# A change to a kernel

A Trainium2 kernel in Tile. Each change is traced through the code before it is run; then its result is given, and at the end why.

## The inputs

From the reference program:

~~~python
D_MODEL = 1024
BATCH = 1
SEQ = 512
DEPTH = 2
HEAD_DIM = 64
SWA_Q_HEADS = 8
SWA_KV_HEADS = 2
SWA_G = SWA_Q_HEADS // SWA_KV_HEADS
DSA_Q_HEADS = 8
DSA_KV_HEADS = 1
DSA_G = DSA_Q_HEADS // DSA_KV_HEADS
IDX_HEADS = 8
IDX_DIM = 32
TOPK_MAX = 256
WINDOW = 128
BLOCK = 128
ROPE_THETA = 10000.0
PLE_DIM = 256
MIX_WIDTH = (SWA_Q_HEADS + DSA_Q_HEADS) * HEAD_DIM
D_FF = -(-(8 * D_MODEL) // (3 * 256)) * 256
DN_ALPHA = (2 * DEPTH) ** 0.25
DN_BETA = (8 * DEPTH) ** -0.25
LN_EPS = 1e-5
NEG = -1e30
IN_SIZES = (SWA_Q_HEADS * HEAD_DIM, SWA_KV_HEADS * HEAD_DIM, SWA_KV_HEADS * HEAD_DIM,
            DSA_Q_HEADS * HEAD_DIM, DSA_KV_HEADS * HEAD_DIM, DSA_KV_HEADS * HEAD_DIM,
            IDX_HEADS * IDX_DIM, IDX_DIM, IDX_HEADS)
IN_COLS = sum(IN_SIZES)
kernel_name = "hymba_swa_sink_dsa_deepnorm_ple"
_drawn_inputs = setup_inputs
def setup_inputs(seed: int = 0) -> dict:
    key = jax.random.key(seed)
    ks = jax.random.split(key, 20)
    nrm = lambda k, shape, scale: jax.random.normal(k, shape, jnp.float32) * scale
    L = DEPTH
    offs = jax.random.randint(ks[2], (BATCH, 1), 0, 1024)
    positions = (offs + jnp.arange(SEQ)[None, :]).astype(jnp.int32)
    return {
        "x": nrm(ks[0], (BATCH, SEQ, D_MODEL), 1.0),
        "p": nrm(ks[1], (DEPTH, BATCH, SEQ, PLE_DIM), 1.0),
        "positions": positions,
        "ln_in_g": 1.0 + nrm(ks[3], (D_MODEL,), 0.02),
        "ln_in_b": nrm(ks[4], (D_MODEL,), 0.02),
        "w_in": nrm(ks[5], (L, D_MODEL, IN_COLS), D_MODEL ** -0.5),
        "attn_sinks": nrm(ks[6], (L, SWA_Q_HEADS), 0.5),
        "idx_k_g": 1.0 + nrm(ks[7], (L, IDX_DIM), 0.02),
        "idx_k_b": nrm(ks[8], (L, IDX_DIM), 0.02),
        "w_o": nrm(ks[9], (L, MIX_WIDTH, D_MODEL), DN_BETA * MIX_WIDTH ** -0.5),
        "ln1_g": 1.0 + nrm(ks[10], (L, D_MODEL), 0.02),
        "ln1_b": nrm(ks[11], (L, D_MODEL), 0.02),
        "w_gu": nrm(ks[12], (L, D_MODEL, 2 * D_FF), D_MODEL ** -0.5),
        "w_down": nrm(ks[13], (L, D_FF, D_MODEL), DN_BETA * D_FF ** -0.5),
        "w_pg": nrm(ks[14], (L, D_MODEL, D_MODEL), D_MODEL ** -0.5),
        "w_pp": nrm(ks[15], (L, PLE_DIM, D_MODEL), DN_BETA * PLE_DIM ** -0.5),
        "ln2_g": 1.0 + nrm(ks[16], (L, D_MODEL), 0.02),
        "ln2_b": nrm(ks[17], (L, D_MODEL), 0.02),
    }
def setup_inputs(seed=0):
    import zlib
    import numpy as np
    out = dict(_drawn_inputs(seed))
    spreads = {}
    factors = {'ln_in_g': 2.79, 'attn_sinks': 22.689, 'idx_k_g': 8.0, 'idx_k_b': 8.0, 'ln_in_b': 2.898}
    for name, (base, spread) in spreads.items():
        noise = np.random.default_rng([zlib.crc32(name.encode()), seed]).standard_normal(out[name].shape)
        drawn = base * np.exp(spread * noise) if base else spread * noise
        out[name] = __import__('jax').numpy.asarray(drawn.astype(out[name].dtype))
    for name, factor in factors.items():
        out[name] = (out[name] * factor).astype(out[name].dtype)
    return out
~~~

## The kernel

This version passes the check below.

~~~python
import math
from contextlib import ExitStack
import numpy as np
import concourse.bass as bass
import concourse.tile as tile
from concourse import mybir
from concourse._compat import with_exitstack
F32 = mybir.dt.float32
F32R = mybir.dt.float32r
I32 = mybir.dt.int32
AF = mybir.ActivationFunctionType
OP = mybir.AluOpType
L = 2
S = 512
D = 1024
NT = S // 128
KT = D // 128
HD = 64
NH = 8
IH = 8
ID = 32
TOPK = 128
FF = 2816
PD = 256
EPS = 1e-5
ALPHA = (2 * L) ** 0.25
NEG = -1e30
TAKEN = -3e38
THETA = 10000.0
QA, KA, QB, KB, QI, NIN = 0, 512, 768, 1280, 1408, 1704
NSLOT, NTMP = 28, 12
D_GI, D_K, D_Q, AHEAD = 9.0, 8.0, 10.0, 2
IDX_PACE, NSTART, R_MAIN, R_TOP = 1.5, 2, 0.75, 0.001
LAG, FILL = dict(a=1, b=2), {2: 6, 5: -2}
QS = [("a", 0), ("a", 1), ("b", 0), ("b", 1)]
class Order:
    def __init__(self):
        self.now = 0.0
        self.held = []
    def later(self, delay, fn):
        self.held.append((self.now + delay, fn))
    def tick(self, cost):
        self.now += cost
        while self.held and self.held[0][0] <= self.now:
            self.held.pop(0)[1]()
    def flush(self):
        while self.held:
            self.held.pop(0)[1]()
    def run(self, *streams):
        live = [[0.0, n, g, r] for n, (g, r) in enumerate(streams)]
        while live:
            live.sort(key=lambda e: e[:2])
            for e in live:
                try:
                    c = next(e[2])
                except StopIteration:
                    live.remove(e)
                    break
                if c is not None:
                    c, pace = c if isinstance(c, tuple) else (c, c)
                    e[0] += pace / e[3]
                    self.tick(c)
                    break
            else:
                assert self.held, "every stream waits"
                self.held.pop(0)[1]()
@with_exitstack
def hybrid_kernel(ctx: ExitStack, tc: tile.TileContext, x, p, positions, ln_in_g, ln_in_b, w_in,
                  attn_sinks, idx_k_g, idx_k_b, w_o, ln1_g, ln1_b, w_gu, w_down, w_pg, w_pp,
                  ln2_g, ln2_b, inv_freq, out):
    nc = tc.nc
    PE, V, A, G, SP = nc.tensor, nc.vector, nc.scalar, nc.gpsimd, nc.sync
    const = ctx.enter_context(tc.tile_pool(name="const", bufs=1))
    wst = ctx.enter_context(tc.tile_pool(name="wst", bufs=3))
    wsp = ctx.enter_context(tc.tile_pool(name="wsp", bufs=5))
    slots = ctx.enter_context(tc.tile_pool(name="slots", bufs=NSLOT))
    tmp = ctx.enter_context(tc.tile_pool(name="tmp", bufs=NTMP))
    small = ctx.enter_context(tc.tile_pool(name="small", bufs=4))
    psum = ctx.enter_context(tc.tile_pool(name="psum", bufs=1, space=bass.MemoryType.PSUM))
    order = Order()
    def bank(tag, bufs, dt=F32):
        return psum.tile([128, 512], dt, name="bank", tag="bank", bufs=8)
    def acc():
        return bank("acc", 4)
    def slot(dt=F32R):
        return slots.tile([128, 512], dt, name="slot", tag="slot")
    def t2k(dt=F32):
        return tmp.tile([128, 512], dt, name="t2k", tag="t2k")
    def sm(n, name):
        return small.tile([128, n], F32, name=name, tag=name)
    def bcast_row(dst, src_ap, off, n):
        return SP.dma_start(dst, bass.AP(tensor=src_ap.tensor, offset=src_ap.offset + off, ap=[[0, 128], [1, n]]))
    posi = const.tile([128, NT], I32, name="posi")
    invf = const.tile([128, 48], F32, name="invf")
    posf = const.tile([128, NT], F32, name="posf")
    sink = const.tile([128, L, NH], F32, name="sink")
    nsink = const.tile([128, L, NH], F32, name="nsink")
    ikg = const.tile([128, L, ID], F32, name="ikg")
    ikb = const.tile([128, L, ID], F32, name="ikb")
    fh = const.tile([128, KT, S], F32R, name="fh")
    fl = const.tile([128, KT, S], F32R, name="fl")
    xt = []
    for t in range(NT):
        xt.append(const.tile([128, D], F32, name=f"x{t}"))
    idf = const.tile([128, 128], F32, name="idf")
    idr = const.tile([128, 128], F32R, name="idr")
    def load_x(t):
        for c in (slice(0, 512), slice(512, D)) if t == 0 else (slice(0, D),):
            SP.dma_start(xt[t][:, c], x[0, t * 128:(t + 1) * 128, c])
    gb4 = t2k()
    for i, row in enumerate((ln_in_g, ln_in_b)):
        SP.dma_start(gb4[2 * i:2 * i + 2], bass.AP(tensor=row.tensor, offset=row.offset, ap=[[512, 2], [1, 512]]))
    load_x(0)
    A.dma_start(posi, bass.AP(tensor=positions.tensor, offset=positions.offset, ap=[[1, 128], [128, NT]]))
    A.dma_start(invf, bass.AP(tensor=inv_freq.tensor, offset=inv_freq.offset, ap=[[0, 128], [1, 48]]))
    gb = {}
    def load_gb(key, g_ap, b_ap, off):
        g_t = const.tile([128, D], F32, name="lng", tag="lng")
        b_t = const.tile([128, D], F32, name="lnb", tag="lnb")
        for dst, src in ((g_t, g_ap), (b_t, b_ap)):
            tc.keep_in_program_order(bcast_row(dst, src, off, D))
        gb[key] = (g_t, b_t)
    wq = []
    def plan(a, *cols, extra=False):
        wq.append((a, cols, extra))
    def rows(w, k, a, c0, c1):
        return w[k * 128:(k + a) * 128, c0:c1]
    def plan_down(w, f):
        wq.append(("raw", w, f))
        for name in ("11", "t1", "21", "t2", "22", "t3", "t4"):
            wq.append(("op", name, name == "t4"))
    GROUPS = ((0, 1), (2, 3), (4, 5), (6, 7), (8, 9), (10,))
    for l in range(L):
        for k, a in ((0, 3), (3, 3), (6, 2)):
            plan(a, rows(w_in[l], k, a, QI, NIN))
        for k in range(0, KT, 2):
            plan(2, rows(w_in[l], k, 2, KA, KA + 256), rows(w_in[l], k, 2, KB, KB + 128))
        for c in (QA, QA + 256, QB, QB + 256):
            for k in range(0, KT, 4):
                plan(4, rows(w_in[l], k, 4, c, c + 256))
        for k0 in (0, 4):
            for h in range(2):
                for k in range(k0, k0 + 4, 2):
                    plan(2, rows(w_o[l], k, 2, h * 512, (h + 1) * 512))
        for fs in GROUPS:
            for f in fs:
                for c in (f * 256, FF + f * 256):
                    for k in range(0, KT, 4):
                        plan(4, rows(w_gu[l], k, 4, c, c + 256))
            if len(fs) == 2:
                plan_down(w_down[l], fs[0])
            else:
                for h in range(2):
                    plan(2, rows(w_down[l], 2 * fs[0], 2, h * 512, (h + 1) * 512))
        for h in range(2):
            for k in range(0, KT, 2):
                plan(2, rows(w_pg[l], k, 2, h * 512, (h + 1) * 512), extra=h == 1)
            plan(2, rows(w_pp[l], 0, 2, h * 512, (h + 1) * 512), extra=h == 1)
    wst_live, w_live = {}, {}
    W_AHEAD, ST_AHEAD = 5, 3
    X_AT = {1: 1, 3: 2, 4: 3}
    wpos = dict(dma=0, split=0, use=0, room=W_AHEAD)
    quarter = {}
    def w_dma(i):
        if wq[i][0] == "op":
            return
        if wq[i][0] == "raw":
            _, w, f = wq[i]
            for q in ("11", "12", "21", "22"):
                h = int(q[1]) - 1
                quarter[q] = [slot(F32) for _ in range(2)]
                for j in range(2):
                    r = (2 * (f + j) + int(q[0]) - 1) * 128
                    SP.dma_start(quarter[q][j], w[r:r + 128, h * 512:(h + 1) * 512])
            return
        a, cols, _ = wq[i]
        n = sum(ap.shape[1] for ap in cols)
        st = wst.tile([128, 1024], F32, name="wst", tag="wst")
        sv = st[:, :a * n].rearrange("p (a n) -> p a n", a=a)
        o = 0
        for ap in cols:
            SP.dma_start(sv[:, :, o:o + ap.shape[1]], ap.rearrange("(a p) n -> p a n", p=128))
            o += ap.shape[1]
        wst_live[i] = st
        if i in X_AT:
            load_x(X_AT[i])
    def w_split(i):
        if wq[i][0] == "raw":
            return
        if wq[i][0] == "op":
            src = quarter[wq[i][1]]
            wpos["room"] -= 1
            w = wsp.tile([128, 2, 1024], F32R, name="wsp", tag="wsp")
            w = w.rearrange("p s (a n) -> p s a n", a=2)
            for j in range(2):
                A.copy(w[:, 0, j], src[j])
                G.tensor_tensor(w[:, 1, j], src[j], w[:, 0, j], OP.subtract)
            if wq[i][1] == "11":
                quarter["t4"] = src
            if wq[i][1] == "t1":
                with tc.issue_after(quarter["after"]):
                    for t4, b, t2 in zip(quarter["t4"], quarter["21"], quarter["t2"]):
                        V.tensor_tensor(t4, b, t2, OP.subtract)
            w_live[i] = [[w[:, r, j] for j in range(2)] for r in range(2)]
            return
        a, cols, extra = wq[i]
        n = sum(ap.shape[1] for ap in cols)
        st = wst_live.pop(i)
        if extra:
            w = [[slot()[:, :n] for _ in range(a)] for _ in range(2)]
            for k in range(a):
                A.copy(w[0][k], st[:, k * n:(k + 1) * n])
                V.tensor_tensor(w[1][k], st[:, k * n:(k + 1) * n], w[0][k], OP.subtract)
            w_live[i] = w
        else:
            wpos["room"] -= 1
            w = wsp.tile([128, 2, 1024], F32R, name="wsp", tag="wsp")
            A.copy(w[:, 0, :a * n], st[:, :a * n])
            G.tensor_tensor(w[:, 1, :a * n], st[:, :a * n], w[:, 0, :a * n], OP.subtract)
            w = w[:, :, :a * n].rearrange("p s (a n) -> p s a n", a=a)
            w_live[i] = [[w[:, r, k] for k in range(a)] for r in range(2)]
    def w_sums(after):
        q = quarter
        q["after"] = after
        q["t1"], q["t2"] = ([t2k() for _ in range(2)] for _ in range(2))
        with tc.issue_after(after):
            for j in range(2):
                V.tensor_tensor(q["t1"][j], q["12"][j], q["11"][j], OP.subtract)
                V.tensor_tensor(q["t2"][j], q["22"][j], q["t1"][j], OP.subtract)
                V.tensor_tensor(q["12"][j], q["22"][j], q["12"][j], OP.subtract)
        q["t3"] = q["12"]
    def w_pump():
        while True:
            go = False
            staged = sum(e[0] != "op" for e in wq[wpos["split"]:wpos["dma"]])
            if wpos["dma"] < len(wq) and staged < ST_AHEAD:
                w_dma(wpos["dma"])
                wpos["dma"] += 1
                go = True
            i = wpos["split"]
            if i < wpos["dma"] and (wpos["room"] or wq[i][0] == "raw" or wq[i][2] is True and wq[i][0] != "op"):
                w_split(i)
                wpos["split"] += 1
                go = True
            if not go:
                return
    def w_take():
        i = wpos["use"]
        if wq[i][0] == "raw":
            i += 1
        wpos["use"] = i + 1
        assert i in w_live, (i, wpos)
        return w_live.pop(i)
    def w_rel():
        wpos["room"] += 1
        w_pump()
    def mm3(o, sh, sl, mh, ml, start, stop, again=False):
        PE.matmul(o, sh, mh, start=start, stop=False, skip_group_check=again)
        PE.matmul(o, sh, ml, start=False, stop=False, skip_group_check=again)
        PE.matmul(o, sl, mh, start=False, stop=stop, skip_group_check=again)
    jp = const.tile([128, 128], I32, name="jp")
    G.iota(jp, pattern=[[1, 128]], base=0, channel_multiplier=-1)
    V.tensor_scalar(idf, jp, 0.0, None, op0=OP.is_equal)
    V.tensor_copy(idr, idf)
    causal = const.tile([128, S], F32, name="causal")
    G.memset(causal[:, :S - 128], 0.0)
    V.tensor_scalar(causal[:, S - 128:], jp, 0.0, NEG, op0=OP.is_gt, op1=OP.mult)
    win = const.tile([128, 256], F32, name="win")
    V.tensor_scalar(win[:, :128], jp, 0.0, NEG, op0=OP.is_le, op1=OP.mult)
    V.tensor_copy(win[:, 128:], causal[:, S - 128:])
    gb_in = []
    for i in range(4):
        ps = bank("gb", 4)
        PE.matmul(ps, idf[:4, i, None].to_broadcast([4, 128]), gb4[:4], start=True, stop=True)
        gb_in.append(ps)
    def tok(t):
        return slice(t * 128, (t + 1) * 128)
    def rstd_of(var, n=1, more=None):
        v = sm(n, f"lnv{n}")
        s = sm(n, f"lns{n}")
        t = sm(n, f"lnt{n}")
        d = 1 if more is None else D
        if more is None:
            V.tensor_scalar(v, var, EPS, None, op0=OP.add)
        else:
            V.tensor_scalar(v, var, more, D * EPS, op0=OP.add, op1=OP.add)
        V.tensor_scalar(s.bitcast(I32), v.bitcast(I32), -0.5, float(0x5F3759DF + (math.frexp(d)[1] - 1) * 2 ** 22),
                        op0=OP.mult, op1=OP.add)
        V.tensor_scalar(v, v, -0.5 / d, None, op0=OP.mult)
        for _ in range(3):
            for i in range(n):
                c = slice(i, i + 1)
                V.tensor_scalar(t[:, c], s[:, c], s[:, c], v[:, c], op0=OP.mult, op1=OP.mult)
                V.tensor_scalar(s[:, c], t[:, c], 1.5, s[:, c], op0=OP.add, op1=OP.mult)
        return s
    stats = {}
    def ln_stats(t, h):
        if h == 0:
            stats[t] = small.tile([128, 2, 6], F32, name="bst", tag="bst")
        V.bn_stats(stats[t][:, h, :], xt[t][:, h * 512:(h + 1) * 512])
    def ln_in(t):
        mv = sm(2, "bmv")
        for h in range(2):
            ln_stats(t, h)
        V.bn_aggr(mv, stats.pop(t))
        halves = [xt[t][:, h * 512:(h + 1) * 512] for h in range(2)]
        for h, c in enumerate(halves):
            V.scalar_tensor_tensor(c, c, mv[:, 0:1], gb_in[h], op0=OP.subtract, op1=OP.mult)
        rs = rstd_of(mv[:, 1:2])
        for h, c in enumerate(halves):
            V.scalar_tensor_tensor(c, c, rs, gb_in[2 + h], op0=OP.mult, op1=OP.add)
    def ln_apply(t, key):
        g_t, b_t = gb[key]
        mv = sm(2, "bmv")
        V.bn_aggr(mv, stats.pop(t))
        lo, hi = slice(0, 512), slice(512, D)
        G.tensor_scalar(xt[t][:, hi], xt[t][:, hi], mv[:, 0:1], None, op0=OP.subtract)
        G.tensor_tensor(xt[t][:, hi], xt[t][:, hi], g_t[:, hi], OP.mult)
        V.scalar_tensor_tensor(xt[t][:, lo], xt[t][:, lo], mv[:, 0:1], g_t[:, lo], op0=OP.subtract, op1=OP.mult)
        rs = rstd_of(mv[:, 1:2])
        for c in (lo, hi):
            V.scalar_tensor_tensor(xt[t][:, c], xt[t][:, c], rs, b_t[:, c], op0=OP.mult, op1=OP.add)
            SP.dma_start(out[0, t * 128:(t + 1) * 128, c], xt[t][:, c])
    def ln_sums(t, sums, key):
        g_t, b_t = gb[key]
        nm, var = sm(1, "lnm"), sm(2, "lnvar")
        V.tensor_scalar(nm, sums[:, 0:1], sums[:, 1:2], -1.0 / D, op0=OP.add, op1=OP.mult)
        for h in range(2):
            A.activation(t2k(), xt[t][:, h * 512:(h + 1) * 512], AF.Square, bias=nm, accum_out=var[:, h:h + 1])
        V.scalar_tensor_tensor(xt[t], xt[t], nm, g_t, op0=OP.add, op1=OP.mult)
        rs = rstd_of(var[:, 0:1], more=var[:, 1:2])
        V.scalar_tensor_tensor(xt[t], xt[t], rs, b_t, op0=OP.mult, op1=OP.add)
    def to_features(t):
        ts = slice(t * 128, (t + 1) * 128)
        for j in range(KT // 4):
            ps = bank("tp", 2)
            for i in range(4):
                k = 4 * j + i
                PE.transpose(ps[:, i * 128:(i + 1) * 128], xt[t][:, k * 128:(k + 1) * 128], idf)
            pv = ps.rearrange("p (a n) -> p a n", a=4)
            A.copy(fh[:, 4 * j:4 * j + 4, ts], pv)
            V.tensor_tensor(fl[:, 4 * j:4 * j + 4, ts], pv, fh[:, 4 * j:4 * j + 4, ts], OP.subtract)
    G.tensor_copy(posf, posi)
    tab64 = const.tile([128, NT, 2, 64], F32, name="tab64")
    tab32 = const.tile([128, NT, 2, 32], F32, name="tab32")
    def split_bits(v, bits):
        e = math.floor(math.log2(abs(v)))
        q = 2.0 ** (e - bits + 1)
        return math.floor(v / q) * q
    def rotary():
        n = NT * 48
        ang, kk, aa, pr = t2k(), t2k(), t2k(), t2k()
        a3 = ang[:, :n].rearrange("p (t f) -> p t f", t=NT)
        G.tensor_tensor(a3, posf[:, :, None].to_broadcast([128, NT, 48]),
                        invf[:, None, :].to_broadcast([128, NT, 48]), OP.mult)
        magic = 1.5 * 2.0 ** 23
        for period, bits, terms in ((2 * math.pi * 4096, 7, 6), (2 * math.pi, 11, 4)):
            G.tensor_scalar(kk[:, :n], ang[:, :n], 1.0 / period, magic, op0=OP.mult, op1=OP.add)
            G.tensor_scalar(kk[:, :n], kk[:, :n], magic, None, op0=OP.subtract)
            rest = period
            for i in range(terms):
                c = split_bits(rest, bits) if i < terms - 1 else float(np.float32(rest))
                rest -= c
                G.tensor_scalar(pr[:, :n], kk[:, :n], -c, None, op0=OP.mult)
                G.tensor_tensor(ang[:, :n], pr[:, :n], ang[:, :n], OP.add)
        lim = 3.1415925
        G.tensor_scalar(ang[:, :n], ang[:, :n], lim, -lim, op0=OP.min, op1=OP.max)
        A.activation(aa[:, :n], ang[:, :n], AF.Sin)
        A.activation(kk[:, :n], ang[:, :n], AF.Sin, scale=0.5)
        G.tensor_tensor(kk[:, :n], kk[:, :n], kk[:, :n], OP.mult)
        G.tensor_scalar(kk[:, :n], kk[:, :n], -2.0, 1.0, op0=OP.mult, op1=OP.add)
        s3 = aa[:, :n].rearrange("p (t f) -> p t f", t=NT)
        c3 = kk[:, :n].rearrange("p (t f) -> p t f", t=NT)
        for tab, f0, h in ((tab64, 0, 32), (tab32, 32, 16)):
            A.copy(tab[:, :, 0, :h], c3[:, :, f0:f0 + h])
            A.copy(tab[:, :, 0, h:], c3[:, :, f0:f0 + h])
            A.copy(tab[:, :, 1, :h], s3[:, :, f0:f0 + h])
            G.tensor_scalar(tab[:, :, 1, h:], s3[:, :, f0:f0 + h], -1.0, None, op0=OP.mult)
    w_pump()
    ln_in(0)
    rotary()
    bcast_row(ikg.rearrange("p a b -> p (a b)"), idx_k_g, 0, L * ID)
    bcast_row(ikb.rearrange("p a b -> p (a b)"), idx_k_b, 0, L * ID)
    bcast_row(sink.rearrange("p a b -> p (a b)"), attn_sinks, 0, L * NH)
    V.tensor_scalar(nsink, sink, -1.0, None, op0=OP.mult)
    def rope(src, t, n, d, hi, lo, dup, each=False, top=None):
        h = d // 2
        tab = tab64 if d == 64 else tab32
        tab = tab[:, t:t + n] if each else tab[:, t, None].to_broadcast([128, n, 2, d])
        t12 = t2k()[:, :2 * n * d].rearrange("p (n c d) -> p n c d", n=n, c=2)
        V.tensor_tensor(t12, src[:, :, None].to_broadcast([128, n, 2, d]), tab, OP.mult)
        t1, t2 = t12[:, :, 0], t12[:, :, 1]
        G.tensor_tensor(t1.rearrange("p n (u i) -> p n u i", u=2), t1.rearrange("p n (u i) -> p n u i", u=2),
                        t2.rearrange("p n (u i) -> p n u i", u=2)[:, :, ::-1], OP.add)
        s = t1 if dup == 1 else t1[:, :, None, :].to_broadcast([128, n, dup, d])
        (top or A.copy)(hi, s)
        G.tensor_tensor(lo, s, hi, OP.subtract)
    def turn(dst, src, n):
        ps = bank("tp", 2, F32R)
        for i in range(n):
            PE.transpose(ps[:, i * 128:(i + 1) * 128], src[:, i * 128:(i + 1) * 128], idr)
        A.copy(dst, ps[:, :n * 128])
    ALL = ((0, 1), (2, 3))
    TAIL = ((0,), (1,), (2,), (3,))
    def from_f(t, k):
        return fh[:, k, tok(t)], fl[:, k, tok(t)]
    def take(n):
        return [w_take() for _ in range(n)]
    def project(ws, n, blocks, lhs, done, rel=0):
        ks = [(i, r, len(w[0])) for i, w in enumerate(ws) for r in range(len(w[0]))]
        ps = [acc() for _ in blocks]
        for k, (i, r, a) in enumerate(ks):
            for o, t in zip(ps, blocks):
                mm3(o[:, :n], *lhs(t, k), ws[i][0][r], ws[i][1][r], k == 0, k == len(ks) - 1)
            if i < rel and r == a - 1:
                w_rel()
            yield 3 * len(blocks) * 0.218 * n / 512
        for o, t in zip(ps, blocks):
            done(t, o)
    for l in range(L):
        kT = {(c, s): slot() for c in range(3) for s in range(2)}
        kiT = slot()
        qiT, qT, work, wi, vt, vb, ma = {}, {}, {}, {}, {}, {}, {}
        ready = set()
        kin, kmv = {}, {}
        def gi_out(t, ps):
            u = t % 2
            if u == 0:
                kin[t] = sm(2 * ID, "kin").rearrange("p (u d) -> p u d", u=2)
                kmv[t] = sm(4, "kmv").rearrange("p (u d) -> p u d", u=2)
            st = sm(6, "kst6")
            V.tensor_copy(kin[t - u][:, u], ps[:, 256:288])
            V.bn_stats(st, ps[:, 256:288])
            V.bn_aggr(kmv[t - u][:, u], st)
            qs = []
            if t > 0:
                wi[t] = small.tile([128, IH], F32, name="wi", tag="wi", bufs=4)
                V.tensor_scalar(wi[t], ps[:, 288:296], IH ** -0.5 * ID ** -0.5, None, op0=OP.mult)
                qs = [slot(), slot()]
                r1 = ps[:, :256].rearrange("p (n d) -> p n d", n=IH)
                for j in range(2):
                    qv = qs[j].rearrange("p (n u s d) -> p n u s d", n=4, u=2, s=2)
                    rope(r1[:, 4 * j:4 * j + 4], t, 4, ID, qv[:, :, :, 0], qv[:, :, :, 1], 2, top=G.tensor_copy)
            if u == 1:
                t0 = t - 1
                kn, mv = kin[t0], kmv[t0]
                rs = rstd_of(mv[:, :, 1], 2)
                for i in range(2):
                    V.scalar_tensor_tensor(kn[:, i], kn[:, i], mv[:, i, 0:1], ikg[:, l], op0=OP.subtract, op1=OP.mult)
                    V.scalar_tensor_tensor(kn[:, i], kn[:, i], rs[:, i:i + 1], ikb[:, l], op0=OP.mult, op1=OP.add)
                ks = slot()
                iv = ks[:, :256].rearrange("p (t s u d) -> p t s u d", t=2, s=2, u=2)
                rope(kn, t0, 2, ID, iv[:, :, 0], iv[:, :, 1], 2, each=True, top=G.tensor_copy)
            def turns():
                if u == 1:
                    turn(kiT[:, t0 * 128:(t + 1) * 128], ks, 2)
                    ready.add(("ki", t0))
                for j, q in enumerate(qs):
                    qiT[t, j] = slot()
                    turn(qiT[t, j], q, 4)
                ready.add(("i", t))
                order.tick(0.6)
            order.later(D_GI, turns)
        def kv_out(t, ps):
            vt[t] = slot(F32)
            G.memset(vt[t][:, :320], 0.0)
            vb[t] = slot()
            G.memset(vb[t][:, :320].bitcast(F32), 0.0)
            kss = []
            for c0, n, o in ((0, 2, 0), (2, 1, 256)):
                ks = slot()
                kv = ks[:, :n * 256].rearrange("p (n s u d) -> p n s u d", n=n, s=2, u=2)
                rope(ps[:, o:o + n * 64].rearrange("p (n d) -> p n d", n=n), t, n, HD, kv[:, :, 0], kv[:, :, 1], 2)
                for i in range(n):
                    v = o + (n + i) * 64
                    if c0 + i < 2:
                        A.copy(vt[t][:, 64 + 128 * (c0 + i):128 * (c0 + i + 1)], ps[:, v:v + 64])
                    else:
                        A.copy(vb[t][:, 64:128], ps[:, v:v + 64])
                        V.tensor_tensor(vb[t][:, 192:256], ps[:, v:v + 64], vb[t][:, 64:128], OP.subtract)
                kss.append((c0, n, ks))
            def turns():
                for c0, n, ks in kss:
                    pt = bank("tp", 2, F32R)
                    for i in range(2 * n):
                        PE.transpose(pt[:, i * 128:(i + 1) * 128], ks[:, i * 128:(i + 1) * 128], idr)
                    for i in range(2 * n):
                        A.copy(kT[c0 + i // 2, i % 2][:, tok(t)], pt[:, i * 128:(i + 1) * 128])
                ready.add(("k", t))
                order.tick(0.4)
            order.later(D_K, turns)
        def q_out(kind, g):
            def f(t, ps):
                qs = slot()
                qv = qs.rearrange("p (n s d) -> p n s d", n=4, s=2)
                rope(ps[:, :256].rearrange("p (n d) -> p n d", n=4), t, 4, HD, qv[:, :, 0], qv[:, :, 1], 1)
                def turns():
                    qo = slot()
                    turn(qo, qs, 4)
                    qT[kind, t, g] = qo
                    ready.add((kind, t, g))
                    order.tick(0.3)
                order.later(D_Q, turns)
            return f
        def wait(*keys):
            while not all(k in ready for k in keys):
                yield None
        def index():
            for t in range(1, NT):
                yield from wait(("i", t), *[("ki", b) for b in range(0, t + 1, 2)])
                nk = (t + 1) * 128
                work[t] = const.tile([128, nk], F32, name=f"work{t}", tag=f"work{t}")
                for h in range(IH):
                    ps = bank("sc", 2)
                    PE.matmul(ps[:, :nk], qiT[t, h // 4][:, (h % 4) * 128:(h % 4 + 1) * 128], kiT[:, :nk],
                              start=True, stop=True)
                    A.activation(ps[:, :nk], ps[:, :nk], AF.Relu)
                    V.scalar_tensor_tensor(work[t], ps[:, :nk], wi[t][:, h:h + 1],
                                           causal[:, S - nk:] if h == 0 else work[t], op0=OP.mult, op1=OP.add)
                    yield 0.22 * nk / 512, IDX_PACE
                ready.add(("w", t))
        def topk():
            for t in range(1, NT):
                yield from wait(("w", t))
                w = work[t]
                for _ in range(TOPK // 8):
                    m8 = sm(8, "m8")
                    V.max(m8, w)
                    V.match_replace(w, m8, w, TAKEN)
                    yield 1e-3
                V.tensor_scalar(w, w, TAKEN / 2, NEG, op0=OP.is_gt, op1=OP.mult)
                ready.add(("s", t))
        def scores(kind, t, g, st):
            if kind == "a":
                k0, nk, c = max(0, t - 1) * 128, (256 if t else 128), g
                mask = win if t else win[:, 128:]
                yield from wait((kind, t, g), *[("k", b) for b in range(max(2, t + 1))])
            else:
                k0, nk, c = 0, (t + 1) * 128, 2
                yield from wait((kind, t, g), *[("k", b) for b in range(max(2, t + 1))], *[("s", t)] * (t > 0))
                mask = work[t] if t else causal[:, S - 128:]
            nn = max(nk, 256)
            per = 512 // nn
            ng, sums = sm(4, "ng"), sm(4, "sums")
            es = []
            for j in range(4):
                if j % per == 0:
                    ps, e = bank("sc", 2), t2k()
                o = j % per * nn
                for s in range(2):
                    PE.matmul(ps[:, o:o + nn], qT[kind, t, g][:, j * 128:(j + 1) * 128], kT[c, s][:, k0:k0 + nn],
                              start=(s == 0), stop=(s == 1))
                es.append(e[:, o:o + nk])
                far = nsink[:, l, 4 * g + j:4 * g + j + 1] if kind == "a" else 3e38
                V.tensor_tensor_reduce(es[j], ps[:, o:o + nk], mask, -HD ** -0.5, far, op0=OP.add, op1=OP.min,
                                       accum_out=ng[:, j:j + 1])
                yield 0.44 * nn / 512
            for j in range(4):
                A.activation(es[j], es[j], AF.Exp, bias=ng[:, j:j + 1], scale=-1.0, accum_out=sums[:, j:j + 1])
            if kind == "a":
                ek = sm(4, "ek")
                G.tensor_tensor(ek, sink[:, l, 4 * g:4 * g + 4], ng, OP.add)
                A.activation(ek, ek, AF.Exp)
                G.tensor_tensor(sums, sums, ek, OP.add)
            V.reciprocal(sums, sums)
            rb = small.tile([128, 256], F32, name="rb", tag="rb", bufs=3)
            G.tensor_copy(rb.rearrange("p (j d) -> p j d", j=4), sums[:, :, None].to_broadcast([128, 4, 64]))
            st.extend([es, rb, k0 // 128, nk // 128])
        def values(kind, t, g, st):
            es, rb, b0, nb = st
            c = g if kind == "a" else 2
            o = acc()[:, :256].rearrange("p (a n) -> p a n", a=2)
            pts = {}
            lag, cost = LAG[kind], (0.65 if kind == "b" else 0.87)
            if kind == "b":
                yield from wait("x read")
            def pv(b):
                for u in range(2):
                    if kind == "b":
                        h, lo = vb[b0 + b][:, 64 - 64 * u:192 - 64 * u], vb[b0 + b][:, 192 - 64 * u:320 - 64 * u]
                        mm3(o, h, lo, pts[b][0][:, u], pts[b][1][:, u], b == 0 and u == 0, b == nb - 1 and u == 1)
                        continue
                    f = 64 + 128 * c - 64 * u
                    PE.matmul(o, vt[b0 + b][:, f:f + 128], pts[b][:, u], start=b == 0 and u == 0,
                              stop=b == nb - 1 and u == 1)
            for b in range(nb):
                ps = bank("tp", 2)
                for j in range(4):
                    PE.transpose(ps[:, j * 128:(j + 1) * 128], es[j][:, b * 128:(b + 1) * 128], idf)
                if kind == "b":
                    pp = [t2k(F32R) for _ in range(2)]
                    A.copy(pp[0], ps)
                    V.tensor_tensor(pp[1], ps, pp[0], OP.subtract)
                    pts[b] = [pt.rearrange("p (a u n) -> p u a n", a=2, u=2) for pt in pp]
                else:
                    pt = t2k()
                    A.copy(pt, ps)
                    pts[b] = pt.rearrange("p (a u n) -> p u a n", a=2, u=2)
                yield 0.44
                if b >= lag:
                    pv(b - lag)
                    yield cost
            pr = bank("tp", 2)
            for a in range(2):
                PE.transpose(pr[:, a * 128:(a + 1) * 128], rb[:, a * 128:(a + 1) * 128], idf)
            tt = t2k()
            rr, of = (tt[:, i * 256:(i + 1) * 256].rearrange("p (a n) -> p a n", a=2) for i in range(2))
            A.copy(rr, pr[:, :256].rearrange("p (a n) -> p a n", a=2))
            yield 0.44
            for b in range(max(0, nb - lag), nb):
                pv(b)
                yield cost
            V.tensor_tensor(of, o, rr, OP.mult)
            if kind == "a":
                m = ma[t, g] = slot().rearrange("p (s a n) -> p s a n", s=2, a=2)
                hi, lo = m[:, 0], m[:, 1]
            else:
                k = 4 + 2 * g
                hi, lo = fh[:, k:k + 2, tok(t)], fl[:, k:k + 2, tok(t)]
            A.copy(hi, of)
            G.tensor_tensor(lo, of, hi, OP.subtract)
            ready.add(("m" + kind, t, g))
        units = [("a", t, g) for g in range(2) for t in range(NT)] + [("b", t, g) for t in range(NT) for g in range(2)]
        def attention():
            st = {}
            for i in range(len(units) + AHEAD):
                gs = []
                if i in FILL:
                    yield 0.0, FILL[i]
                if i < len(units):
                    st[i] = []
                    gs.append(scores(*units[i], st[i]))
                if i >= AHEAD:
                    gs.append(values(*units[i - AHEAD], st.pop(i - AHEAD)))
                while gs:
                    none = True
                    for g in list(gs):
                        try:
                            c = next(g)
                        except StopIteration:
                            gs.remove(g)
                            none = False
                            continue
                        if c is not None:
                            none = False
                            yield c
                    if none:
                        yield None
        def res_out(h, scale, norm=None, stat=False):
            c = slice(h * 512, (h + 1) * 512)
            def f(t, ps):
                if stat:
                    if h == 0:
                        stats[t] = sm(2, "lnsum")
                    V.tensor_tensor_reduce(xt[t][:, c], ps, xt[t][:, c], 1.0, 0.0, op0=OP.add, op1=OP.add,
                                           accum_out=stats[t][:, h:h + 1])
                elif scale is None:
                    V.tensor_tensor(xt[t][:, c], ps, xt[t][:, c], OP.add)
                else:
                    V.scalar_tensor_tensor(xt[t][:, c], xt[t][:, c], scale, ps, op0=OP.mult, op1=OP.add)
                if norm is not None:
                    ln_sums(t, stats.pop(t), norm)
            return f
        def from_ma(t, k):
            m = ma[t, k // 2]
            return m[:, 0, k % 2], m[:, 1, k % 2]
        def queries(kind, g):
            ws = take(2)
            for b in ALL:
                yield from project(ws, 256, b, from_f, q_out(kind, g), 2 * (b is ALL[-1]))
        def start():
            ws = take(3)
            for t in range(NT):
                if l == 0 or t == 3:
                    to_features(t)
                    yield 0.9
                if l == 0 and t + 1 < NT:
                    ln_in(t + 1)
                yield from project(ws, 296, (t,), from_f, gi_out, 3 * (t == 3))
            ws = take(4)
            for b in ALL:
                yield from project(ws, 384, b, from_f, kv_out, 4 * (b is ALL[-1]))
            for q in QS[:NSTART]:
                yield from queries(*q)
        def rest():
            for q in QS[NSTART:]:
                yield from queries(*q)
            ready.add("x read")
            yield from wait(*[("ma", t, g) for t in range(NT) for g in range(2)])
            for h in range(2):
                ws = take(2)
                for b in ALL:
                    yield from project(ws, 512, b, from_ma, res_out(h, ALPHA), 2 * (b is ALL[-1]))
        order.run((start(), 1.0), (index(), 1.0))
        load_gb(("1", l), ln1_g, ln1_b, l * D)
        order.run((rest(), R_MAIN), (attention(), 1.0), (topk(), R_TOP))
        order.flush()
        wo = [take(2), take(2)]
        def last_o():
            for b in TAIL:
                for h in range(2):
                    yield from project(wo[h], 512, b, lambda t, k: from_f(t, k + 4),
                                       res_out(h, None, ("1", l) if h == 1 else None, True), 2 * (b is TAIL[-1]))
        order.run((last_o(), 1.0))
        load_gb(("2", l), ln2_g, ln2_b, l * D)
        def gate_up(first, made):
            ps = {}
            ws = take(4)
            def product(j, f, k, r):
                wh, wl = (ws[2 * j + k // 4][s][k % 4][:, f * 128:(f + 1) * 128] for s in range(2))
                mm3(ps[j, f][:, r], wh, wl, fh[:, k, r], fl[:, k, r], k == 0, k == KT - 1)
            def finish(f):
                a = t2k()
                A.activation(a, ps[0, f], AF.Silu)
                V.tensor_tensor(a, ps[1, f], a, OP.mult)
                made(f, a)
            if first:
                to_features(0)
                to_features(1)
                for j in range(2):
                    ps[j, 0], ps[j, 1] = acc(), acc()
                    for k in range(KT):
                        for f in range(2):
                            product(j, f, k, slice(0, 256))
                    to_features(2 + j)
            r = slice(256, 512) if first else slice(0, 512)
            for f in range(2):
                if (0, f) not in ps:
                    ps[0, f] = acc()
            for k in range(KT):
                for f in range(2):
                    product(0, f, k, r)
                if k % 4 == 3:
                    w_rel()
            for f in range(2):
                if (1, f) not in ps:
                    ps[1, f] = acc()
                for k in range(KT):
                    product(1, f, k, r)
                    if f == 1 and k % 4 == 3:
                        w_rel()
                finish(f)
        def parts(src, pair=None):
            h = pair or [slot()[:, :src.shape[1]] for _ in range(2)]
            A.copy(h[0], src)
            end = V.tensor_tensor(h[1], src, h[0], OP.subtract)
            return h, end.ins
        def factors(r):
            lo, hi = slice(0, 256), slice(256, 512)
            def made(f, a):
                r[f] = a
                if f == 0:
                    a11 = slot()
                    r["11"], _ = parts(a[:, lo], [a11[:, lo], a11[:, hi]])
                    r["q"] = t2k()
                    V.tensor_tensor(r["q"][:, lo], a[:, lo], a[:, hi], OP.subtract)
                    return
                e, o = r.pop(0), r.pop(1)
                q1, q2 = t2k(), r.pop("q")
                s12 = [slot(), slot()]
                V.tensor_tensor(q1[:, lo], e[:, hi], o[:, hi], OP.add)
                r["s1"], _ = parts(q1[:, lo], [p[:, lo] for p in s12])
                odd, _ = parts(o)
                V.tensor_tensor(q1[:, hi], q1[:, lo], e[:, lo], OP.subtract)
                r["s2"], _ = parts(q1[:, hi], [p[:, hi] for p in s12])
                V.tensor_tensor(q2[:, hi], o[:, lo], q1[:, hi], OP.subtract)
                s34, r["end"] = parts(q2)
                for name, src, c in (("12", odd, lo), ("22", odd, hi), ("s3", s34, lo), ("s4", s34, hi)):
                    r[name] = [p[:, c] for p in src]
            return made
        def down(hs, first):
            seen = set()
            def add(half, h, ps):
                for u in range(2):
                    t = 2 * half + u
                    res_out(h, ALPHA if first and (t, h) not in seen else None)(t, ps[u])
                    seen.add((t, h))
            def product(left, w, ps, fs, new, stop):
                for u in range(2):
                    c = slice(u * 128, (u + 1) * 128)
                    for f in fs:
                        sh, sl = hs[f][left]
                        mm3(ps[u], sh[:, c], sl[:, c], w[0][f], w[1][f], new and f == 0, stop and f == 1, True)
            pa, pc, pb = ([acc(), acc()] for _ in range(3))
            three = tuple(zip(("11", "s1", "12"), take(3), (pa, pc, pb), ((0, 0), (1, 1), (0, 0))))
            for f in range(2):
                for left, w, ps, out in three:
                    product(left, w, ps, (f,), True, True)
                    if f == 1:
                        w_rel()
                        add(*out, ps)
            for left, ps, out in (("s2", pa, (0, 1)), ("s4", pc, (0, 1)), ("s3", pa, (1, 1)), ("22", pa, (1, 0))):
                w = w_take()
                product(left, w, ps, (0, 1), False, True)
                w_rel()
                add(*out, ps)
        for gi, fs in enumerate(GROUPS):
            hs = []
            for f in fs:
                if len(fs) == 2:
                    hs.append({})
                    gate_up(f == 0, factors(hs[-1]))
                    if f == fs[0]:
                        w_sums(hs[0]["end"])
                else:
                    gate_up(False, lambda f, a: hs.append(parts(a)[0]))
                if gi == 1 and f == fs[0]:
                    pT = {}
                    for k in range(2):
                        ps = bank("tp", 2)
                        for t in range(NT):
                            o = t % 2 * 256 + k * 128
                            PE.transpose(ps[:, tok(t)], pin[t // 2][:, o:o + 128], idf)
                        pT[k] = [slot(), slot()]
                        A.copy(pT[k][0], ps)
                        V.tensor_tensor(pT[k][1], ps, pT[k][0], OP.subtract)
            if gi == 0:
                pin = [slot(F32), slot(F32)]
                for i in range(2):
                    SP.dma_start(pin[i].rearrange("p (t n) -> p t n", t=2),
                                 p[l, 0, i * 256:(i + 1) * 256].rearrange("(t p) n -> p t n", p=128))
            if len(fs) == 2:
                down(hs, gi == 0)
                continue
            for h in range(2):
                ps = [acc() for _ in range(NT)]
                n = len(hs)
                for j in range(n):
                    if j % 2 == 0:
                        w = w_take()
                    for t in range(NT):
                        mm3(ps[t], hs[j][0][:, tok(t)], hs[j][1][:, tok(t)], w[0][j % 2], w[1][j % 2],
                            j == 0, j == n - 1)
                    if j % 2 == 1:
                        w_rel()
                for t in range(NT):
                    res_out(h, None)(t, ps[t])
        wg = [take(5) if h == 0 else None for h in range(2)]
        for b in TAIL:
            for h in range(2):
                if wg[h] is None:
                    wg[h] = take(5)
                ws = wg[h]
                c = slice(h * 512, (h + 1) * 512)
                ps = [acc() for _ in b]
                pq = [bank("sc", 2) for _ in b]
                for k in range(KT):
                    w = ws[k // 2]
                    for i, t in enumerate(b):
                        mm3(ps[i], *from_f(t, k), w[0][k % 2], w[1][k % 2], k == 0, k == KT - 1)
                    if b is TAIL[-1] and h == 0 and k % 2 == 1:
                        w_rel()
                for k in range(2):
                    w = ws[4]
                    for i, t in enumerate(b):
                        mm3(pq[i], pT[k][0][:, tok(t)], pT[k][1][:, tok(t)], w[0][k], w[1][k], k == 0, k == 1)
                if b is TAIL[-1] and h == 0:
                    w_rel()
                for i, t in enumerate(b):
                    a = t2k()
                    A.activation(a, ps[i], AF.Sigmoid)
                    V.tensor_tensor(a, pq[i], a, OP.mult)
                    if l == L - 1:
                        V.tensor_tensor(xt[t][:, c], xt[t][:, c], a, OP.add)
                        ln_stats(t, h)
                        if h == 1:
                            ln_apply(t, ("2", l))
                    else:
                        if h == 0:
                            stats[t] = sm(2, "lnsum")
                        V.tensor_tensor_reduce(xt[t][:, c], xt[t][:, c], a, 1.0, 0.0, op0=OP.add, op1=OP.add,
                                               accum_out=stats[t][:, h:h + 1])
                        if h == 1:
                            ln_sums(t, stats.pop(t), ("2", l))
            if l < L - 1 and b == (2,):
                to_features(0)
                to_features(1)
        if l < L - 1:
            to_features(2)
_INS = ["x", "p", "positions", "ln_in_g", "ln_in_b", "w_in", "attn_sinks", "idx_k_g", "idx_k_b", "w_o",
        "ln1_g", "ln1_b", "w_gu", "w_down", "w_pg", "w_pp", "ln2_g", "ln2_b"]
def kernel(**inputs):
    import concourse.bacc as _bacc
    from concourse.bass_utils import run_bass_kernel_spmd as _run
    nc = _bacc.Bacc("TRN2", target_bir_lowering=False, num_devices=1)
    arrays, args = {}, []
    ins = [(n, np.ascontiguousarray(np.asarray(inputs[n]))) for n in _INS]
    inv = np.concatenate([THETA ** -(np.arange(h, dtype=np.float32) / np.float32(h)).astype(np.float64)
                          for h in (HD // 2, ID // 2)]).astype(np.float32)
    for name, a in ins + [("inv_freq", inv)]:
        arrays[f"in_{name}_dram"] = a
        args.append(nc.dram_tensor(f"in_{name}_dram", a.shape, mybir.dt.from_np(a.dtype), kind="ExternalInput").ap())
    o = nc.dram_tensor("out_0_dram", (1, S, D), F32, kind="ExternalOutput").ap()
    with tile.TileContext(nc, schedule_with_timeline_sim=True) as tc:
        hybrid_kernel(tc, *args, o)
    r = _run(nc, [arrays], core_ids=[0])
    return r.results[0]["out_0_dram"]
~~~

## The check

Each version is built for the chip and then run in the instruction-level simulator with its race detector on. The run must end, and the outputs must be finite and agree with the reference within bounds. A version can fail by a data race, a semaphore race, a deadlock, NaN or inf, wrong values, a read of memory that it has not written, or a refusal by the build. The simulator fills memory that was never written with NaN and refuses most reads of bytes that still belong to an earlier tile. Tile gives a tile its slot at its first write; tiles of one tag take their slots in the order in which the code first writes them, while other ready work may be reordered; a deadlock over slots is found when the kernel is built.

## Change 1, to the kernel above

~~~diff
--- before.py
+++ after.py
@@ -349,7 +349,7 @@
         return math.floor(v / q) * q
     def rotary():
         n = NT * 48
-        ang, kk, aa, pr = t2k(), t2k(), t2k(), t2k()
+        ang, kk, aa = t2k(), t2k(), t2k()
         a3 = ang[:, :n].rearrange("p (t f) -> p t f", t=NT)
         G.tensor_tensor(a3, posf[:, :, None].to_broadcast([128, NT, 48]),
                         invf[:, None, :].to_broadcast([128, NT, 48]), OP.mult)
@@ -361,8 +361,7 @@
             for i in range(terms):
                 c = split_bits(rest, bits) if i < terms - 1 else float(np.float32(rest))
                 rest -= c
-                G.tensor_scalar(pr[:, :n], kk[:, :n], -c, None, op0=OP.mult)
-                G.tensor_tensor(ang[:, :n], pr[:, :n], ang[:, :n], OP.add)
+                G.scalar_tensor_tensor(ang[:, :n], kk[:, :n], -c, ang[:, :n], op0=OP.mult, op1=OP.add)
         lim = 3.1415925
         G.tensor_scalar(ang[:, :n], ang[:, :n], lim, -lim, op0=OP.min, op1=OP.max)
         A.activation(aa[:, :n], ang[:, :n], AF.Sin)
~~~

### Trace

1. The diff, in order.
 - Hunk 1: `rotary` no longer takes `pr` from `t2k()`. The pool tag `t2k` (12 slots of [128, 512] F32) has one tile fewer; `ang`, `kk`, `aa` stay.
 - Hunk 2: the pair `G.tensor_scalar(pr, kk, -c, None, mult)` and `G.tensor_tensor(ang, pr, ang, add)` becomes one `G.scalar_tensor_tensor(ang, kk, -c, ang, mult, add)` on GpSimd. Shapes are [128, 192], since n = 4·48. No PSUM and no hand-written semaphore is touched.

2. Remaining names. Is `pr` read anywhere later in `rotary`? After the loop the code reads `ang`, `kk`, `aa` only: `A.activation(aa[:, :n], ang[:, :n], AF.Sin)`, then `kk`, then `s3` and `c3`. The `pr` in `values` is its own local, `pr = bank("tp", 2)`. No dangling name.

3. Slots. Before, the `t2k` order was gb4, ang, kk, aa, pr, then the rope tiles. After, it lacks pr. Live early tiles are gb4, ang, kk, aa: 4 of 12. Later tiles come one place earlier in the order of first writes, with releases generated from each tile's accessors. Could the shift make a cycle? Every early `t2k` tile has readers already in the code that do not depend on later `t2k` tiles, and one claim fewer only loosens the sequence. Space is reserved per tag by NTMP, so SBUF use is unchanged.

4. Arithmetic. Is op order the same? `scalar_tensor_tensor(out, in0, scalar, in1, op0, op1)` is used in the kernel as (in0 op0 scalar) op1 in1: `V.scalar_tensor_tensor(c, c, mv[:, 0:1], gb_in[h], op0=OP.subtract, op1=OP.mult)` subtracts the mean and then multiplies by gain. So the new line gives kk·(−c) + ang, as before.
 First trip: period 2π·4096 ≈ 25735.9, bits 7, six terms; kk is a small integer. Positions reach at most 1023 + 511 = 1534, so ang ≤ 1534 and kk = round(1534/25735.9) = 0; all six trips add zero.
 Second pass: period 2π, kk up to 244 (8 bits), c of 11 bits for the first three terms, so products fit 19 bits and are exact in fp32. The last term is a full fp32 constant of tiny size. Whether the product is rounded before the add matters only in that last term, far below the angle's last bits. Values stay the same either way.

5. In place. Output `ang` is also in1. The old code did `G.tensor_tensor(ang, pr, ang, ADD)` with the same aliasing, and here too each element's output address equals its input address, so every element is read before its own write. No shifted overlap exists.

6. Ordering. Consecutive trips are GpSimd read-after-write on `ang`. The Trainium skill warns that Pool instructions are no barrier between Q7 cores when one core reads partitions another wrote; here core k reads and writes its own partitions 16k to 16k+15. Tile also tracks RAW on the tile and emits the waits. The reader `A.activation(aa, ang, Sin)` depends on the clamp, which depends on the last trip. The removed `pr` hazards vanish with `pr`.

7. Legality on the engine. Is `scalar_tensor_tensor` permitted on GpSimd? All other uses printed are `V.scalar_tensor_tensor`: in `ln_in`, `ln_apply`, `ln_sums`, `index`, `gi_out`, `res_out`. GpSimd elsewhere runs only `tensor_scalar`, `tensor_tensor`, `tensor_copy`, `memset`, `iota`. In `ln_apply` the high half is deliberately split: `G.tensor_scalar(..., subtract)` followed by `G.tensor_tensor(..., mult)`, while the low half on the Vector engine is a single `V.scalar_tensor_tensor`. The same computation is thus written as two instructions exactly where the engine is GpSimd. That pattern points to the fused form being unavailable on Pool. The Trainium skill does not list which engines accept this instruction; its GPSIMD page names `tensor_tensor`, `iota`, `memset`, `tensor_copy` among the operations and states that PSUM is out of reach. Operands are all SBUF F32, so nothing else is illegal. Whether the builder refuses the opcode is not on the printed lines, but the split in `ln_apply` and the original split in `rotary` are evidence in that direction.

8. Weighing. Data flow, slots, ordering and values all close: the replacement computes the same angles with one tile fewer. The one open item is the engine's acceptance of the fused instruction, and the code's repeated avoidance of it on GpSimd makes a refusal at build the likelier single failure. If it is accepted, the output should agree. The forecast is a build refusal over the GpSimd instruction, with a pass as the alternative.

Verdict before the run: the build refuses it (chance of passing: 42 in 100).

### Result

The version was refused by the build.

~~~text
ValueError: I-184: Engine Pool is invalid for TensorScalarPtr instruction. Must be DVE. A scalar_tensor_tensor runs only on the Vector engine (DVE), and the compiler refuses the program. Use nc.vector.scalar_tensor_tensor
  line 894, in kernel: hybrid_kernel(tc, *args, o)
  line 380, in hybrid_kernel: rotary()
  line 364, in rotary: G.scalar_tensor_tensor(ang[:, :n], kk[:, :n], -c, ang[:, :n], op0=OP.mult, op1=OP.add)
~~~

## Trying a fix

Step 7 found this fault: message I-184 refuses `G.scalar_tensor_tensor` in `rotary` because engine Pool is invalid for it and only the Vector engine runs it. Moving that line to `V` keeps the fusion and the removal of `pr`. Every other printed `scalar_tensor_tensor` already uses `V`.

~~~diff
--- before.py
+++ after.py
@@ -362,5 +362,5 @@
                 c = split_bits(rest, bits) if i < terms - 1 else float(np.float32(rest))
                 rest -= c
-                G.scalar_tensor_tensor(ang[:, :n], kk[:, :n], -c, ang[:, :n], op0=OP.mult, op1=OP.add)
+                V.scalar_tensor_tensor(ang[:, :n], kk[:, :n], -c, ang[:, :n], op0=OP.mult, op1=OP.add)
         lim = 3.1415925
         G.tensor_scalar(ang[:, :n], ang[:, :n], lim, -lim, op0=OP.min, op1=OP.max)
~~~

The instruction now sits on the engine that the message names, with F32 operands in SBUF that all start at partition 0. The ten trips compute kk·(−c) + ang as before. New are the crossings between GpSimd and Vector around each period, which Tile orders through `ang` and `kk`. No slot is added, and no wait can close a cycle, since the chain needs only earlier work. A shifted schedule that exposes something else is the small remaining risk. Chance of passing: 94 in 100.

The patched version passed the check.

The run confirms that moving the line to `V` cures the fault, with `pr` gone and the outputs within bounds; the patched version was not run on a chip. It keeps the fusion and the dropped tile. What it gives up is that `rotary` no longer does this arithmetic wholly on GpSimd: ten instructions now take their turn in the Vector queue, with waits between the two engines around each period.

## Why change 1 failed

The deciding rule comes from the message: a `scalar_tensor_tensor` is accepted on the Vector engine alone, whatever its shapes and values. Before the change these lines were safe because GpSimd was given the work as a `tensor_scalar` into `pr` and a `tensor_tensor` into `ang`, both of which it may run.

On a chip. The build refuses this version, so no program exists and nothing reaches a chip.

The trace in hindsight. Step 7 decided it. It rested partly on inference from the kernel's habits; the message now settles that doubt.

Step 4's "Values stay the same either way" was not shown to hold bit for bit. The run of the patched version shows only that the outputs agree within bounds, with the fused line on the Vector engine. Its "kk = round(1534/25735.9) = 0" is right: the quotient is about 0.06.

Step 3 gives the old `t2k` order as "gb4, ang, kk, aa, pr", which is the order of the `t2k()` calls. A slot is given at the first write, and the loop writes `pr` before `A.activation` first writes `aa`, so the order of slots was gb4, ang, kk, pr, aa. Its count is right: gb4, ang, kk, aa make 4 of 12.

The patched version also ran with one `t2k` tile fewer and with the in-place write, and it met no deadlock and no race. For that version this bears out step 3's answer that the shift of slots makes no cycle, and step 5. It does not bear out the GpSimd-to-GpSimd order of step 6 between trips, since the trips now follow each other on the Vector engine.

To carry over. When a change gives an engine an instruction that the kernel did not issue there before, as when two GpSimd instructions are fused into one, check that the instruction is allowed on that engine; a kernel that issues it only through the Vector engine, and splits it on GpSimd, is evidence that it is not.
